# A change to a kernel

A Trainium2 kernel in raw Bass. Each change is traced through the code before it is run; then its result is given, and at the end why.

## The inputs

From the reference program:

~~~python
D_MODEL = 1024
BATCH = 1
SEQ = 1024
DEPTH = 2
DEC_BATCH = 8
DEC_SEQ = 4
PAST_LEN = 2048
PAGE_SIZE = 128
D_MIX = D_MODEL
H_A = 4
W_A = (3 * D_MIX) // 8
DV_A = W_A // H_A
DK_A = DV_A // 2
CHUNK_A = 128
POOL_WINDOWS = (2, 4, 8, 16)
G_B = 4
W_B = D_MIX // 4
CG_B = W_B // G_B
POOL_HIST = 15
DH_C = 64
W_C = D_MIX - W_A - W_B
H_C = W_C // DH_C
Q_BLOCK = 128
D_FF = 4 * D_MODEL
EPS = 1e-6
FGATE_BIAS_C = 3.0
IN_SIZES = (H_A * DK_A, H_A * DK_A, W_A, H_A, H_A, W_A, W_B, W_C, W_C, W_C, H_C)
N_IN = H_A * DK_A * 2 + W_A * 2 + H_A * 2 + W_B + W_C * 3 + H_C
kernel_name = "hymba_mlstm_pool_fox_decode_step"
_drawn_inputs = setup_inputs
def setup_inputs(seed: int = 0) -> dict:
    key = jax.random.key(seed)
    ks = jax.random.split(key, 26)
    f32 = jnp.float32
    def nrm(k, shape, s):
        return jax.random.normal(k, shape, f32) * s
    n_pages = PAST_LEN // PAGE_SIZE
    n_phys = (5 * DEC_BATCH * n_pages + 3) // 4
    page_table = jax.random.permutation(ks[0], n_phys)[:DEC_BATCH * n_pages].reshape(DEC_BATCH, n_pages).astype(jnp.int32)
    off_fa = col_offset(4)
    off_fc = col_offset(10)
    gate_off = jnp.zeros((N_IN,), f32)
    gate_off = gate_off.at[off_fa:off_fa + H_A].set(jnp.linspace(3.0, 6.0, H_A))
    gate_off = gate_off.at[off_fc:off_fc + H_C].set(FGATE_BIAS_C)
    return {
        "x_prompt": nrm(ks[1], (BATCH, SEQ, D_MODEL), 1.0),
        "x_sample": nrm(ks[2], (DEC_BATCH, DEC_SEQ, D_MODEL), 1.0),
        "c_prompt": nrm(ks[3], (BATCH, D_MODEL), 1.0),
        "c_sample": nrm(ks[4], (DEC_BATCH, D_MODEL), 1.0),
        "cache_k": nrm(ks[5], (DEPTH, n_phys, PAGE_SIZE, H_C, DH_C), 1.0),
        "cache_v": nrm(ks[6], (DEPTH, n_phys, PAGE_SIZE, H_C, DH_C), 1.0),
        "cache_logf": jax.nn.log_sigmoid(nrm(ks[7], (DEPTH, n_phys, PAGE_SIZE, H_C), 1.0) + FGATE_BIAS_C),
        "page_table": page_table,
        "state_C": nrm(ks[8], (DEPTH, DEC_BATCH, H_A, DV_A, DK_A), 0.1),
        "state_n": nrm(ks[9], (DEPTH, DEC_BATCH, H_A, DK_A), 0.1),
        "state_m": nrm(ks[10], (DEPTH, DEC_BATCH, H_A), 0.5),
        "state_pool": nrm(ks[11], (DEPTH, DEC_BATCH, POOL_HIST, W_B), 1.0),
        "w_ada": nrm(ks[12], (DEPTH, D_MODEL, 6 * D_MODEL), 0.5 * D_MODEL ** -0.5),
        "b_ada": nrm(ks[13], (DEPTH, 6 * D_MODEL), 0.02),
        "g_norm1": 1.0 + nrm(ks[14], (DEPTH, D_MODEL), 0.05),
        "g_norm2": 1.0 + nrm(ks[15], (DEPTH, D_MODEL), 0.05),
        "w_in": nrm(ks[16], (DEPTH, D_MODEL, N_IN), D_MODEL ** -0.5),
        "b_in": nrm(ks[17], (DEPTH, N_IN), 0.02) + gate_off[None, :],
        "g_head_a": 1.0 + nrm(ks[18], (DEPTH, H_A, DV_A), 0.05),
        "w_pool": nrm(ks[19], (DEPTH, G_B, CG_B, CG_B), CG_B ** -0.5),
        "s_pool": 1.0 + nrm(ks[20], (DEPTH, W_B), 0.1),
        "w_out": nrm(ks[21], (DEPTH, D_MIX, D_MODEL), D_MIX ** -0.5),
        "w_up": nrm(ks[22], (DEPTH, D_MODEL, D_FF), D_MODEL ** -0.5),
        "w_down": nrm(ks[23], (DEPTH, D_FF, D_MODEL), D_FF ** -0.5),
        "g_final": 1.0 + nrm(ks[24], (D_MODEL,), 0.05),
    }
def setup_inputs(seed=0):
    import zlib
    import numpy as np
    out = dict(_drawn_inputs(seed))
    spreads = {}
    factors = {'cache_logf': 4.945, 'g_head_a': 8.0, 's_pool': 3.16}
    for name, (base, spread) in spreads.items():
        noise = np.random.default_rng([zlib.crc32(name.encode()), seed]).standard_normal(out[name].shape)
        drawn = base * np.exp(spread * noise) if base else spread * noise
        out[name] = __import__('jax').numpy.asarray(drawn.astype(out[name].dtype))
    for name, factor in factors.items():
        out[name] = (out[name] * factor).astype(out[name].dtype)
    return out
~~~

## The kernel

This version passes the check below. Parts that the changes do not touch are left out, as marked.

~~~python
import numpy as np
import concourse.bass as bass
from concourse import mybir
from concourse.alu_op_type import AluOpType as ALU
F32, F32R, I32, BF16 = mybir.dt.float32, mybir.dt.float32r, mybir.dt.int32, mybir.dt.bfloat16
ACT = mybir.ActivationFunctionType
AXX = mybir.AxisListType.X
P = 128
LAYERS, DM, DFF = 2, 1024, 4096
SEQ, NB, NT = 1024, 8, 4
NS = NB * NT
TOK = SEQ + NS
NCH, CW = 3, TOK // 3
KT = DM // P
# ... lines 15 to 24 left out
QA, KA, VA, GT, OA, U, QC, KC, VC, NF = 0, 2, 4, 7, 8, 11, 13, 16, 19, 22
# ... lines 26 to 38 left out
def trunk(nc, xT, cT, consts, suffix, params, g_final, w_first, first_params, w_ada, next_params, w_in, w_out, w_ff, state, hist, kv, lfT, pages,
# ... lines 40 to 51 left out
    ROW = TOK * 4
# ... lines 53 to 67 left out
    F = tile("F", [P, NF, TOK], F0)
# ... lines 69 to 71 left out
    raw = [tile(f"raw{s}", [P, KT, P], W0 + 4096 * s) for s in range(2)]
    whi = [tile(f"whi{s}", [P, KT, P], W0 + 4096 * (2 + s), F32R) for s in range(2)]
    wlo = [tile(f"wlo{s}", [P, KT, P], W0 + 4096 * (4 + s), F32R) for s in range(2)]
# ... lines 75 to 86 left out
    def sem(name):
        if name not in named:
            named[name] = nc.alloc_semaphore(name)
            sems.append(named[name])
        return named[name]
# ... lines 92 to 110 left out
    sq_last = [tile(f"square_last{s}", [P, TOK], F0 + (13 + s) * ROW) for s in range(2)]
    ss = tile("squares", [P, TOK], F0 + 12 * ROW)
# ... lines 113 to 119 left out
    SUMS = ("squared", "added")
    ROOTS = ("summed", "rooted", "inverted", "spread")
    HALVES = ("chain", "few", "scaled", "modded", "high", "low")
    def norm(name, parts):
        return {n: sem(f"{name}_{n}") for n in parts}
    def square(act, N, j, total, parts):
        if j >= 3:
            act.wait_ge(N["added"], j - 2)
        nc.scalar.activation(total[:] if j == 0 else parts[j % 2][:], x[:, j, :], ACT.Square).then_inc(N["squared"], 1)
    def add_square(dve, N, j, total, parts):
        if j == 0 or j == KT - 1:
            return
        dve.wait_ge(N["squared"], j + 1)
        if j >= 2:
            dve.wait_ge(N["added"], j - 1)
        nc.vector.tensor_tensor(total[:], total[:], parts[j % 2][:], ALU.add).then_inc(N["added"], 1)
    i_norm = norm("start", SUMS)
    i_in, i_x, i_con, i_cond, i_sig, i_cs = (sem(f"start_{n}") for n in ("loaded", "rows_in", "constants", "conditions", "sigmoid", "silu"))
    i_seg, i_scan, i_off, i_sum, i_out, i_suf = (sem(f"start_{n}") for n in ("segments", "scanned", "offsets", "sums", "sums_out", "suffix"))
    i_g = [sem(f"start_gathered{l}") for l in range(LAYERS)]
    a_loaded = [sem(f"start_ada{s}") for s in range(4)]
    a_done, a_taken, a_folded, a_moved, a_padded = (sem(f"start_ada_{n}") for n in ("done", "taken", "folded", "moved", "padded"))
    pages_n = lfT.shape[0] // LAYERS
    HP = HC * PG
    Glf = [tile(f"Glf{l}", [P, HC, PG], aH0 + 4 * HP * l) for l in range(LAYERS)]
    seg = tile("seg", [P, HC, PG], aH0 + 4 * HP * LAYERS)
    suf = tile("suf", [P, P], aH0 + 4 * HP * (LAYERS + 1))
# ... lines 147 to 160 left out
    def spread_roots(pe, N):
        pe.wait_ge(N["inverted"], 1)
        for half in range(2):
            for g in (half, 2 + half):
                r = slice(32 * g, 32 * g + 32)
                last = nc.tensor.matmul(PS[:, 6 + g // 2, NQ * half:NQ * (half + 1)], con[r, CONST["head"]][:, 0:P], rr[r, 0:NQ],
                                        start=True, stop=True, skip_group_check=True)
            if half == 0:
# ... lines 169 to 171 left out
            pe.wait_ge(N["spread"], half + 1)
# ... lines 173 to 183 left out
    def scale_rows(dve, N, sc, sh):
        link = chain_on(dve, N["chain"])
        def lower_half(k):
            dve.wait_ge(N["high"], k + 1)
            nc.vector.tensor_tensor(aL[:, k, 0:SEQ], plain[k % 4][:], aH[:, k, 0:SEQ].bitcast(F32), ALU.subtract).then_inc(N["low"], 1)
        def sample_columns():
# ... lines 190 to 195 left out
            link(nc.vector.tensor_copy(aH[:, :, SEQ:TOK], few[:]))
            nc.vector.tensor_tensor(aL[:, :, SEQ:TOK], few[:], aH[:, :, SEQ:TOK].bitcast(F32), ALU.subtract).then_inc(N["few"], 1)
        for k in range(KT):
# ... lines 199 to 205 stand in the diff
        lower_half(KT - 2)
        lower_half(KT - 1)
    def stream(name, source, spot=lambda n: n % 2, home=lambda n: (whi[n % 2], wlo[n % 2]), freed=lambda n: NCH * (n - 1) if n >= 2 else 0, landed_before=0):
        loaded = [sem(f"{name}_loaded{i}") for i in range(2)]
        s = {n: sem(f"{name}_{n}") for n in ("high", "split", "done", "room", "used")}
        def landed(n):
            return 16 * sum(spot(i) == spot(n) for i in range(landed_before, n + 1))
        def load(sp, n):
# ... lines 214 to 216 left out
            sp.dma_start(raw[spot(n)][:], source(n).rearrange("a p k n -> (a p) k n")).then_inc(loaded[spot(n)], 16)
        def split_high(pool, n):
            pool.wait_ge(loaded[spot(n)], landed(n))
            if freed(n):
                pool.wait_ge(s["done"], freed(n))
            nc.gpsimd.tensor_copy(home(n)[0][:], raw[spot(n)][:]).then_inc(s["high"], 1)
        def split_low(dve, n):
            wh, wl = home(n)
            dve.wait_ge(s["high"], n + 1)
            nc.vector.tensor_tensor(wl[:], raw[spot(n)][:], wh[:].bitcast(F32), ALU.subtract).then_inc(s["split"], 1)
        return s, load, split_high, split_low
    def part_product(p, part, k, high, low, home=None):
        wh, wl = home or (whi[p], wlo[p])
# ... lines 230 to 235 left out
        for part in range(NCH):
# ... lines 237 to 284 left out
    BLOCKS = 2 * KT // 2
    first = len(sems)
    i_norm.update(norm("norm1", ROOTS))
# ... lines 288 to 294 stand in the diff
        def _(sp):
# ... lines 296 to 301 stand in the diff
                for q in range(4):
                    sp.dma_start(past_sums[l, 8 * q:8 * q + HC].rearrange("h b (n s) -> (b n) h s", s=PG), Glf[l][q::4]).then_inc(i_out, 16)
            sp.dma_start(cs[:], cT).then_inc(i_cond, 16)
            with nc.allow_non_contiguous_dma(reason="one page a partition"):
                sp.dma_start(pcol[:], pages.rearrange("a n -> n a")).then_inc(i_cond, 16)
            ada(0)
# ... lines 308 to 328 stand in the diff
                sums_out(l)
            sp.dma_start(gfin[:], g_final).then_inc(i_in, 16)
# ... lines 331 to 334 left out
        def _(pool):
# ... lines 336 to 338 left out
            for l in range(LAYERS):
                pool.indirect_dma_start(out=Glf[l][:].rearrange("p h n -> p (h n)"), out_offset=None, in_=lfT,
                                        in_offset=bass.IndirectOffsetOnAxis(ap=pcol[:], axis=0),
# ... lines 342 to 345 left out
        def _(act):
            act.wait_ge(i_cond, 32)
            nc.scalar.activation(sig[:], cs[:].rearrange("p a b -> p (a b)"), ACT.Sigmoid).then_inc(i_sig, 1)
            for i in range(BLOCKS):
                act.wait_ge(a_done, i + 1)
                if i >= 2:
                    act.wait_ge(a_folded, i - 1)
# ... lines 353 to 362 stand in the diff
                pe.wait_ge(a_loaded[i % 4], 16 * (i // 4) + 16)
                if i >= 2:
# ... lines 365 to 380 left out
            def offsets(l):
                if l == 0:
                    pe.wait_ge(i_suf, 16)
                pe.wait_ge(i_scan, l + 1)
                nc.tensor.matmul(PS[:, 4, 8 * l:8 * l + HC], suf[:], Glf[l][:, :, PG - 1], start=True, stop=True).then_inc(i_off, 1)
            pe.wait_ge(a_padded, 2)
            for i in range(BLOCKS):
# ... lines 388 to 394 left out
                if i == SUMMED_AT:
                    pe.wait_ge(i_norm["added"], KT - 2)
                    pe.wait_ge(i_norm["squared"], KT)
                    sum_squares(pe, i_norm, ss, sq_last[(KT - 1) % 2])
                if i == SPREAD_AT:
                    spread_roots(pe, i_norm)
            fold(BLOCKS - 1)
        @block.vector
        def _(dve):
# ... lines 404 to 418 left out
            for i in range(BLOCKS):
# ... lines 420 to 424 left out
                if i in OFFSETS_AT:
                    l = OFFSETS_AT[i]
# ... lines 427 to 441 stand in the diff
            dve.wait_ge(a_padded, 3)
            dve.wait_ge(i_w["split"], 2)
# ... lines 444 to 460 left out
    def phase_norm(S, N, first, dest, sc, sh):
# ... lines 462 to 474 left out
        def spread(pe, ph):
            w = WIDE[ph] // 4
            pe.wait_ge(N["inverted"], first + ph + 1)
            for half in range(2):
# ... lines 479 to 483 left out
                pe.wait_ge(N["spread"], 2 * (first + ph) + half + 1)
# ... lines 485 to 502 left out
        def low(dve, ph, k):
            dve.wait_ge(N["high"], KT * (first + ph) + k + 1)
            r = prompt(ph)
            nc.vector.scalar_tensor_tensor(dl[:, k, r], buffer(ph, k)[:, 0:tokens(ph)], mod[:, sh + k, 0:1], dh[:, k, r].bitcast(F32),
                                           ALU.add, ALU.subtract).then_inc(N["low"], 1)
        def samples(dve, link):
# ... lines 509 to 516 left out
            nc.vector.tensor_tensor(dl[:, :, SEQ:TOK], few_[:], dh[:, :, SEQ:TOK].bitcast(F32), ALU.subtract).then_inc(N["few"], 1)
# ... lines 518 to 528 left out
    NPAN = len(ORDER)
# ... lines 530 to 561 left out
    def projection(l):
        begun = l > 0
        s, load, split_high, split_low = stream("in", lambda n: w_in[l * NPAN + n:l * NPAN + n + 1], spot=lambda n: n % 2 if n < 6 else 0,
# ... lines 565 to 567 left out
        biased, spilled, gated, zeroed, par_loaded = (sem(f"in_{n}") for n in ("biased", "spilled", "gated", "zeroed", "parameters"))
        logs_done, rows_done, exped, turned_rows, cols_done = (sem(f"rows_{n}") for n in ("logs", "ready", "exp", "turned", "columns"))
        row_store, pool_load, pool_store, late_load, late_store = (sem(f"in_{n}") for n in ("rows_out", "history", "pool_out", "state", "late_out"))
        averaged, pooled, mixed_pool, tails = (sem(f"pool_{n}") for n in ("averaged", "product", "moved", "tails"))
        names = ("query", "scores", "maxima", "clipped", "exp", "masked", "weighted", "out", "decay", "scaled", "values", "valued",
                 "keys", "update", "state", "moved", "squares", "rooted", "normal", "heads", "joined")
        S = {n: sem(f"unit_{n}") for n in names}
        chain = sem("in_chain")
        cached, cacheable = sem("in_values_moved"), sem("in_values_turned")
# ... lines 577 to 580 left out
        ada_loaded = [sem(f"ada_loaded{i}") for i in range(3)]
        ada_rows, ada_taken, ada_folded, ada_moved, ada_clean = (sem(f"ada_{n}") for n in ("rows", "taken", "folded", "moved", "clean"))
# ... lines 583 to 596 left out
        with nc.Block() as block:
            @block.sync
            def _(sp):
                if begun:
                    sp.dma_start(par[:], params[bass.ds(l, 1)].rearrange("a p n -> (a p) n")).then_inc(par_loaded, 16)
                sp.dma_start(x_spill, x[:]).then_inc(spilled, 16)
                with nc.allow_non_contiguous_dma(reason="rows of 15"):
                    for j in range(2):
                        sp.dma_start(ext[:, j, :, 0:HIST], hist[bass.ds(l, 1), :, j].rearrange("a p b n -> (a p) b n")).then_inc(pool_load, 16)
# ... lines 606 to 609 left out
                for n in range(2, NPAN):
# ... lines 611 to 613 left out
                    for g in loads_at.get(n, ()):
                        for i in groups[g][1]:
                            load_ada(i)
                    if n == 8:
                        sp.wait_ge(rows_done, 2)
                        sp.dma_start(o_lf[bass.ds(l, 1)].rearrange("a p n -> (a p) n"), LC[0:HC, :]).then_inc(row_store, 16)
                        sp.dma_start(o_m[bass.ds(l, 1)].rearrange("a p n -> (a p) n"), mtrow[0:HA, SEQ - 1:SEQ]).then_inc(row_store, 16)
                        with nc.allow_non_contiguous_dma(reason="32 values"):
                            sp.dma_start(o_ms[bass.ds(l, 1)].rearrange("a p n -> (a p) n"), sam(mtrow)[:, :, NT - 1]).then_inc(row_store, 16)
                        sp.wait_ge(tails, 1)
                        sp.dma_start(o_pool[bass.ds(l, 1)].rearrange("a p b n -> (a p) b n"), tail[:]).then_inc(pool_store, 16)
                        for j in range(2):
                            sp.dma_start(o_pools[bass.ds(l, 1), :, j].rearrange("a p b n -> (a p) b n"), ext[:, j, :, NT:NT + HIST]).then_inc(pool_store, 16)
                sp.wait_ge(S["query"], CH + 1)
                sp.wait_ge(S["scaled"], CH + 1)
                sp.dma_start(C0[:], state[bass.ds(l, 1)].rearrange("a p b n -> (a p) b n")).then_inc(late_load, 16)
                sp.wait_ge(S["state"], CH)
                for e in range(2):
                    sp.dma_start(o_C[bass.ds(l, 1), 64 * e:64 * e + 64].rearrange("a p b n -> (a p) b n"),
                                 CT[64 * e:64 * e + 64].rearrange("p (b e) n -> p b e n", e=2)[:, :, e]).then_inc(late_store, 16)
                sp.wait_ge(s["room"], NCH * 18)
                sp.dma_start(o_k[bass.ds(l, 1)].rearrange("a p b n -> (a p) b n"), F[:, KC:KC + 3, :]).then_inc(late_store, 16)
# ... lines 636 to 643 stand in the diff
                    ch, n = UNITS[u]
                    pool.wait_ge(S["exp"], u + 1)
                    v_ = E[u % 2][0:n, :].rearrange("p (h t) -> p h t", h=HA)[:, :, 0:n]
# ... lines 647 to 655 left out
                split_high(pool, 2)
# ... lines 657 to 659 left out
                nc.gpsimd.tensor_copy(F[32:32 + HA, GT, :], F[96:96 + HA, QA, :]).then_inc(gated, 1)
                pool.wait_ge(gated, 1)
                nc.gpsimd.tensor_copy(F[0:HA, GT, :], F[32:32 + HA, QA, :]).then_inc(gated, 1)
                pool.wait_ge(gated, 2)
                pool.wait_ge(s["room"], 2 * NCH)
                nc.gpsimd.tensor_copy(F[64:64 + HC, GT, :], F[32:32 + HC, QA + 1, :]).then_inc(gated, 1)
                pool.wait_ge(gated, 3)
                for n in range(3, START):
                    split_high(pool, n)
# ... lines 669 to 675 left out
                split_high(pool, START)
                for n in range(START, NPAN):
                    if n + 1 < NPAN:
                        split_high(pool, n + 1)
# ... lines 680 to 872 left out
            def _(act):
# ... lines 874 to 884 left out
                def pool_moved(j):
                    act.wait_ge(pooled, j + 1)
                    nc.scalar.activation(three(F[:, U + j, :]), PS[:, 3:6, 0:CW], ACT.Identity, scale=par[:, PARAM["pool"]][:, j:j + 1]).then_inc(mixed_pool, 1)
# ... lines 888 to 943 left out
                for n in range(2, NPAN):
# ... lines 945 to 949 left out
                    if n == 14:
                        act.wait_ge(row_store, 48)
# ... lines 952 to 992 left out
            def _(dve):
# ... lines 994 to 1008 left out
                def maxima():
# ... lines 1010 to 1022 left out
                    nc.vector.tensor_tensor(w[:, SEQ:TOK].rearrange("p (b t) -> p b t", b=NB), sam(R3), end(sam(Mrow), NB, NT),
                                            ALU.subtract).then_inc(rows_done, 1)
# ... lines 1025 to 1027 left out
                    nc.vector.tensor_tensor(sam(arow), per_token(m0), sam(Mrow), ALU.subtract).then_inc(rows_done, 1)
# ... lines 1029 to 1033 left out
                def averages(j):
                    if j == 0:
# ... lines 1036 to 1039 left out
                        nc.vector.tensor_copy(tail[:], F[:, U:U + 2, SEQ - HIST:SEQ]).then_inc(tails, 1)
# ... lines 1041 to 1240 left out
    KVp = [tile(f"KVp{i}", [P, 2 * HC * DH], a) for i, a in enumerate(kv0)]
# ... lines 1242 to 1265 left out
    NU = len(units)
    chunks = lambda u: units[u][1] // 4 + 1
    LAST = 3 * NB - 1
    assert LAST + 2 == NU + 1
    slots = []
    def slot_table():
        def take(key, owner):
            slots.append((key, owner))
        for i in range(NU + 2):
            if i < NU and i % CH == 0:
# ... lines 1276 to 1286 stand in the diff
            if i >= 2:
                take(("mixed", i - 2), "act")
            if i == 0:
# ... lines 1290 to 1297 stand in the diff
    index = {key: i for i, (key, _) in enumerate(slots)}
    emptied = [sum(o == owner for _, o in slots[:i + 1]) for i, (_, owner) in enumerate(slots)]
    bank = {key: 4 + i % 4 for i, (key, _) in enumerate(slots)}
    piece = {}
    for u in range(NU):
        for e in range(2):
            for a in range(chunks(u)):
                piece[u, e, a] = len(piece)
    piece_user = [u for u, e, a in piece]
    def attention(l):
# ... lines 1308 to 1313 stand in the diff
        def is_full(eng, key):
            eng.wait_ge(S["filled"], index[key] + 1)
        def is_empty(eng, key):
# ... lines 1317 to 1321 left out
        with nc.Block() as block:
            @block.sync
            def _(sp):
                def sums_of(b):
                    rows = past_sums[bass.ds(l, 1), :, b].rearrange("a r (o n) -> (a r) o n", o=1).to_broadcast([32, NT, PAST // 4])
# ... lines 1327 to 1329 left out
                for i in range(NB * STEPS):
                    b, step = divmod(i, STEPS)
                    if step == 0 and b >= 3:
                        is_full(sp, ("past turned", b - 3))
                        sums_of(b)
                    if i >= RING:
                        sp.wait_ge(S["past_mixed"], i - RING + 1)
                    for q in range(GP):
                        n = b * PAGES + step * GP + q
                        page = sp.value_load(ptab[0:1, n:n + 1], min_val=0, max_val=kv.shape[1] - 1)
                        sp.dma_start(KVp[GP * (i % RING) + q][:], kv[bass.ds(l, 1), bass.ds(page, 1)].rearrange("a c p n -> (a c p) n"))\
# ... lines 1341 to 1347 stand in the diff
                nc.gpsimd.tensor_copy(future[:], c("tri")).then_inc(S["masks"], 1)
                nc.gpsimd.memset(Qb[:], 0.0).then_inc(S["zero"], 1)
# ... lines 1350 to 1353 left out
                for j in range(3):
                    for e in range(2):
                        r = hp(e)
                        h = 2 * j + e
                        nc.gpsimd.tensor_copy(Qb[r, :, j, h * NT:(h + 1) * NT], F[r, QC + j, SEQ:TOK].rearrange("p (b t) -> p b t", b=NB))\
# ... lines 1359 to 1366 left out
                for i in range(NU):
# ... lines 1368 to 1372 left out
                    b, part = divmod(i, 3)
# ... lines 1374 to 1376 left out
                    if part == 0:
                        pool.wait_ge(S["past_exp"], b + 1)
# ... lines 1379 to 1384 stand in the diff
                    for half in range(2):
                        for e in range(2):
                            key = ("forget", j, e, half)
                            has_room(pe, key)
                            nc.tensor.matmul(PS[:, bank[key], :], con[0:HC, CONST["head"]][:, (2 * j + e) * P:(2 * j + e + 1) * P],
                                             F[0:HC, GT, half * 512:(half + 1) * 512], start=True, stop=True).then_inc(S["filled"], 1)
                def query_key(i):
# ... lines 1392 to 1395 left out
                    for half in range(qb // 4 + 1):
                        m = min(512, n - 512 * half)
                        for e in range(2):
                            nc.tensor.matmul(PS[:, 2 * e + half, 0:m], F[hp(e), QC + j, qb * P:(qb + 1) * P],
                                             F[hp(e), KC + j, 512 * half:512 * half + m], start=True, stop=half < qb // 4)
# ... lines 1401 to 1404 left out
                def turn(u):
                    for e in range(2):
                        pe.wait_ge(S["scaled"], 2 * u + e + 1)
                        for a in range(chunks(u)):
                            key = ("turned", u, e, a)
# ... lines 1410 to 1413 left out
                def mixed(u):
                    j, qb = units[u]
                    key = ("mixed", u)
# ... lines 1417 to 1459 left out
                def past_mixed(b):
                    key = ("past mixed", b)
                    has_room(pe, key)
                    is_empty(pe, ("past turned", b))
                    for step in range(STEPS):
                        i = b * STEPS + step
                        for q in range(GP):
                            last = nc.tensor.matmul(PS[32 * q:32 * q + 32, bank[key], 0:HC * DH], PTs[b % 2][:, step, 32 * q:32 * q + 32],
                                                    KVp[GP * (i % RING) + q][:, HC * DH:2 * HC * DH], start=step == 0,
                                                    stop=step == STEPS - 1 and q < GP - 1, skip_group_check=True)
                        last.then_inc(S["past_mixed"], 1)
                    is_empty(pe, ("new turned", b))
                    nc.tensor.matmul(PS[96:128, bank[key], 0:HC * DH], PTn[b % 2][:, 96:128], vC[0:NS, CH, :], start=False, stop=True,
                                     skip_group_check=True).then_inc(S["filled"], 1)
# ... lines 1474 to 1494 left out
                for i in range(NU + 2):
                    if i < NU:
# ... lines 1497 to 1505 stand in the diff
                        mixed(i - 2)
                    if i == 0:
# ... lines 1508 to 1515 stand in the diff
                        turn_weights()
                    if i == LAST + 2:
                        pick()
            def turned_copy(eng, copy, name, u):
                for e in range(2):
                    for a in range(chunks(u)):
                        key = ("turned", u, e, a)
                        if slots[index[key]][1] == name:
                            is_full(eng, key)
                            at_ = piece[u, e, a]
                            if at_ >= 6:
                                is_full(eng, ("mixed", piece_user[at_ - 6]))
                            m = min(4, units[u][1] + 1 - 4 * a)
                            copy(PT[at_ % 6][:, 0:m, :], PS[:, bank[key], 0:m * P].rearrange("p (k n) -> p k n", k=m)).then_inc(S[name], 1)
            @block.vector
            def _(dve):
                link = chain_on(dve, S["chain"])
                def forget(j):
# ... lines 1534 to 1539 stand in the diff
                def lows(i):
                    j, qb = units[i]
                    n = (qb + 1) * P
                    for e in range(2):
# ... lines 1544 to 1546 left out
                        if i >= 2:
                            is_full(dve, ("turned", i - 2, e, chunks(i - 2) - 1))
# ... lines 1549 to 1552 left out
                def new():
                    key = ("new",)
                    is_full(dve, key)
# ... lines 1556 to 1561 left out
                def scores(b):
                    key = ("scores", b)
                    is_full(dve, key)
# ... lines 1565 to 1570 left out
                def past_mixed(b):
                    key = ("past mixed", b)
                    is_full(dve, key)
                    if b:
                        dve.wait_ge(S["selected"], b)
                    mask = c("own").rearrange("p (h o) -> p h o", o=1).to_broadcast([P, HC, DH])
                    nc.vector.tensor_tensor(picked[:], PS[:, bank[key], 0:HC * DH].rearrange("p (h d) -> p h d", h=HC), mask, ALU.mult)\
                        .then_inc(S["dve"], 1)
                    is_empty(dve, key)
                    nc.vector.tensor_reduce(OsB[:, b, :], picked[:].rearrange("p h d -> p d h"), axis=AXX, op=ALU.add).then_inc(S["selected"], 1)
                def gather_stats():
                    key = ("stats",)
                    is_full(dve, key)
# ... lines 1584 to 1586 left out
                    nc.vector.tensor_tensor(four(share[:]), wide_top, four(both[:, 0, :]), ALU.subtract).then_inc(S["gap"], 1)
# ... lines 1588 to 1592 left out
                def pick_weights():
                    key = ("weights",)
                    is_full(dve, key)
# ... lines 1596 to 1600 left out
                def picked_out():
                    key = ("picked",)
                    is_full(dve, key)
                    link(nc.vector.tensor_copy(F[:, QC:QC + 3, SEQ:TOK].rearrange("p j (b t) -> p j b t", b=NB),
                                               PS[:, bank[key], 0:12 * NB].rearrange("p (b j t) -> p j b t", b=NB, j=3)))
                four = lambda a: a.rearrange("p (q r) -> p q r", q=4)
                wide_top = top[:].rearrange("p (o r) -> p o r", o=1).to_broadcast([NB, 4, 32])
                for i in range(NU + 2):
                    if i < NU:
# ... lines 1610 to 1632 stand in the diff
                copy = lambda out, in_: nc.scalar.activation(out, in_, ACT.Copy)
                def forget(j):
# ... lines 1635 to 1640 stand in the diff
                def exps(i):
                    n = (units[i][1] + 1) * P
                    for e in range(2):
# ... lines 1644 to 1646 left out
                def mixed(u):
                    j, qb = units[u]
                    key = ("mixed", u)
                    is_full(act, key)
                    copy(F[:, QC + j, qb * P:(qb + 1) * P], PS[:, bank[key], 0:P]).then_inc(S["act"], 1)
# ... lines 1652 to 1656 left out
                def past_turned(b):
                    key = ("past turned", b)
                    is_full(act, key)
                    if b >= 2:
                        is_full(act, ("past mixed", b - 2))
                    copy(PTs[b % 2][:], PS[:, bank[key], :].rearrange("p (k n) -> p k n", k=GP)).then_inc(S["act"], 1)
                    key = ("new turned", b)
                    is_full(act, key)
                    copy(PTn[b % 2][:], PS[0:NS, bank[key], 0:P]).then_inc(S["act"], 1)
                for i in range(NU + 2):
                    if i < NU:
# ... lines 1668 to 1670 left out
                    if 1 <= i <= NU:
                        turned_copy(act, copy, "act", i - 1)
                    b, part = divmod(i, 3)
# ... lines 1674 to 1682 left out
    def out_and_mlp(l):
# ... lines 1684 to 1710 left out
        s, load, split_high, split_low = stream("ff", lambda n: w_out[l * KT + n:l * KT + n + 1] if n < KT else
# ... lines 1712 to 1715 left out
        reload, high, late_high, mixed, chain, residual, stored = (sem(f"out_{n}") for n in
# ... lines 1717 to 1721 left out
        ada_single = sem("ada_loaded_single")
        ada_rows, ada_taken, ada_folded, ada_moved, ada_clean, nxt_loaded = (sem(f"ada_{n}") for n in ("rows", "taken", "folded", "moved", "clean", "next"))
# ... lines 1724 to 1729 left out
        with nc.Block() as block:
# ... lines 1731 to 1754 left out
                            sp.dma_start(y[:, k, COLS[ph]], out_rows[:, k, COLS[ph]]).then_inc(stored, 16)
                    sp.wait_ge(stored, 32 * KT)
            @block.gpsimd
# ... lines 1758 to 1765 stand in the diff
                    split_high(pool, part + 1)
                for n in range(4, KT):
                    split_high(pool, n)
                for n in range(KT, AHEAD):
                    split_high(pool, n)
            @block.tensor
            def _(pe):
# ... lines 1773 to 1786 left out
                def third(n, part, operands, tile_ready=None, half=None):
                    for k in range(KT):
# ... lines 1789 to 1791 left out
                        if half and k == 4:
                            half()
# ... lines 1794 to 1832 left out
                by_phases(0, (hH, hL), lambda part, k: pe.wait_ge(mixed, KT * part + k + 1))
# ... lines 1834 to 1862 left out
            def _(act):
# ... lines 1864 to 1905 left out
                for k in range(KT):
                    nc.scalar.activation(hH[:, k, cut(0)], F[:, MIX[k], cut(0)], ACT.Copy).then_inc(high, 1)
# ... lines 1908 to 1927 left out
            def _(dve):
# ... lines 1929 to 1941 left out
                def mix_low(part, k):
# ... lines 1943 to 1946 left out
                    nc.vector.tensor_tensor(hL[:, k, cut(part)], F[:, MIX[k], cut(part)], hH[:, k, cut(part)].bitcast(F32), ALU.subtract).then_inc(mixed, 1)
# ... lines 1948 to 1963 left out
                def add_part(run, ph, j):
# ... lines 1965 to 1972 left out
                    nc.vector.tensor_tensor(t, t, S[f"square{j % 2}"][:, 0:WIDE[ph]], ALU.add).then_inc(N["added"], 1)
# ... lines 1974 to 1980 left out
                def by_phases(run):
# ... lines 1982 to 1984 left out
                    for ph in range(2):
                        for j in range(KT):
                            beside = tiles_beside.get(j, ()) if ph else ()
                            if ph and j == 1:
                                invert(dve, 0)
                            if ph and not final:
                                for k in tiles_beside.get(j - 1, ()):
# ... lines 1992 to 1997 left out
                            if ph == 0:
# ... lines 1999 to 2001 left out
                                if j + 2 < KT:
                                    split_low(dve, START_OF[run] + j + 2)
                            if ph and j in (1, 2) and not final:
                                split_low(dve, START_OF[run] + KT + j - 1)
                    if not final:
# ... lines 2007 to 2014 stand in the diff
                dve.sem_inc(s["used"], KT)
                mid[3](dve, 1)
                mid[7](dve, link)
                for g in range(FF_GROUPS):
                    for j in range(KT):
# ... lines 2020 to 2022 left out
                        if n == KT:
                            split_low(dve, n + 2)
# ... lines 2025 to 2027 left out
                        nc.vector.tensor_tensor(aL[:, j, :], t, aH[:, j, :].bitcast(F32), ALU.subtract).then_inc(s["used"], 1)
                        if n > KT:
                            split_low(dve, n + 2)
                    if g < last_group:
                        for j in range(KT):
# ... lines 2033 to 2037 left out
                            split_low(dve, n + 2)
# ... lines 2039 to 2187 left out
~~~

## The check

Each version is built for the chip and then run in the instruction-level simulator with its race detector on. The run must end, and the outputs must be finite and agree with the reference within bounds. A version can fail by a data race, a semaphore race, a deadlock, NaN or inf, wrong values, a read of memory that it has not written, or a refusal by the build. The simulator fills memory that was never written with NaN and refuses most reads of bytes that still belong to an earlier tile. The race detector takes semaphore waits and drains, with what follows from them, as order. Queue order serves between TensorE's matmuls and transposes, except in the row-tile case below; on another engine it does not order a compute instruction's write after an earlier compute instruction's read, whatever the distance. It also counts as data races, when nothing orders them, two engines on one PSUM bank and 32-partition quadrant, reads included; two matmuls from different row tiles of one tiling mode into one bank and quadrant; and two Pool instructions in which different Q7 cores both read or both write the same 16 partitions, the cores being counted from each operand's start partition. A wait on an engine's compute instruction covers its earlier compute instructions. Most reads of SBUF or PSUM bytes last written under another tensor's name are refused, padding included.

## Change 1, to the kernel above

~~~diff
--- before.py
+++ after.py
@@ -199,7 +199,7 @@
             if k >= 4:
                 dve.wait_ge(N["low"], k - 3)
             nc.vector.tensor_tensor(two(plain[k % 4][:]), two(x[:, k, 0:SEQ]), PS[:, 6:8, :], ALU.mult).then_inc(N["scaled"], 1)
-            if k == 1:
+            if k == 0:
                 sample_columns()
             if k >= 2:
                 lower_half(k - 2)
@@ -288,7 +288,8 @@
     i_par = sem("in_parameters")
     i_w, first_load, first_high, first_low = stream("in", lambda n: w_in[n:n + 1])
     TURN = [BLOCKS // 2 + i for i in range(BLOCKS // 2)] + list(range(BLOCKS // 2))
-    SUMMED_AT, SPREAD_AT = 6, 7
+    SUMMED_AT, SPREAD_AT = 5, 6
+    squared_after = {1: (0, 1, 2, 3), 2: (4, 5), 3: (6, 7)}
     OFFSETS_AT = {2: 0, 3: 1}
     with nc.Block() as block:
         @block.sync
@@ -296,6 +297,7 @@
             def ada(i):
                 if i >= 4:
                     sp.wait_ge(a_done, i - 3)
+                    sp.wait_ge(a_loaded[(i - 2) % 4], 16 * ((i - 2) // 4 + 1))
                 sp.dma_start(wada[i % 4][:], w_first[TURN[i]]).then_inc(a_loaded[i % 4], 16)
             def sums_out(l):
                 sp.wait_ge(i_sum, l + 1)
@@ -308,21 +310,28 @@
             sp.dma_start(con[:], consts).then_inc(i_con, 16)
             sp.dma_start(nxt[:], first_params).then_inc(i_con, 16)
             ada(1)
-            for half in range(2):
+            sp.dma_start(suf[:], suffix).then_inc(i_suf, 16)
+            def rows_in(half):
                 k = slice(KT // 2 * half, KT // 2 * (half + 1))
                 sp.dma_start(x[:, k, :], xT[:, k, :]).then_inc(i_x, 16)
-            sp.dma_start(suf[:], suffix).then_inc(i_suf, 16)
+            sp.wait_ge(a_loaded[0], 16)
+            rows_in(0)
+            sp.wait_ge(a_loaded[1], 16)
             ada(2)
+            sp.wait_ge(i_x, 16)
+            rows_in(1)
+            sp.wait_ge(a_loaded[2], 16)
             ada(3)
+            sp.wait_ge(i_x, 32)
             sp.wait_ge(i_seg, 3)
             for l in range(LAYERS):
                 for q in range(4):
                     sp.dma_start(past_sums[l, 8 * q + HC:8 * q + 8].rearrange("r b n -> r (b n)"), none[:]).then_inc(i_out, 16)
             ada(4)
             ada(5)
+            first_load(sp, 0)
             ada(6)
-            for n in range(2):
-                first_load(sp, n)
+            first_load(sp, 1)
             ada(7)
             sp.dma_start(par[:], params[0]).then_inc(i_par, 16)
             for l in range(LAYERS):
@@ -353,10 +362,9 @@
                 nc.scalar.activation(first_rows[i % 2][:], PS[:, i % 2, 0:256], ACT.Copy).then_inc(a_taken, 1)
                 if i == SUMMED_AT:
                     root(act, i_norm)
-                if 2 <= i <= 5:
-                    act.wait_ge(i_x, 16 if i <= 3 else 32)
-                    for j in (2 * i - 4, 2 * i - 3):
-                        square(act, i_norm, j, ss, sq_last)
+                for j in squared_after.get(i, ()):
+                    act.wait_ge(i_x, 16 if j < KT // 2 else 32)
+                    square(act, i_norm, j, ss, sq_last)
         @block.tensor
         def _(pe):
             def rows(i):
@@ -427,15 +435,15 @@
                     dve.wait_ge(i_off, l + 1)
                     o = PS[:, 4, 8 * l:8 * l + HC].rearrange("p (h o) -> p h o", o=1).to_broadcast([P, HC, PG])
                     nc.vector.tensor_tensor(Glf[l][:], Glf[l][:], o, ALU.add).then_inc(i_sum, 1)
-                if 2 <= i <= 5:
-                    for j in (2 * i - 4, 2 * i - 3):
-                        add_square(dve, i_norm, j, ss, sq_last)
+                for j in squared_after.get(i + 1, ()):
+                    add_square(dve, i_norm, j, ss, sq_last)
                 if i == BLOCKS // 2 - 1:
                     dve.wait_ge(a_moved, BLOCKS // 2)
                     scale_and_gain(SC1, nxt[:, NEXT["g1"]]).then_inc(a_padded, 1)
-                if i == SUMMED_AT:
+                if i == SUMMED_AT - 1:
                     dve.wait_ge(i_norm["rooted"], 1)
                     nc.vector.reciprocal(rr[:], rr[:]).then_inc(i_norm["inverted"], 1)
+                if i == BLOCKS - 2:
                     for n in range(2):
                         first_low(dve, n)
             dve.wait_ge(a_moved, BLOCKS)
@@ -636,8 +644,8 @@
                 sp.wait_ge(S["state"], CH + 1)
                 sp.dma_start(o_Cs[bass.ds(l, 1)].rearrange("a p b n -> (a p) b n"), C0[:]).then_inc(late_store, 16)
                 sp.wait_ge(s["room"], NCH * NPAN)
-                sp.dma_start(o_v[bass.ds(l, 1)].rearrange("a p b n -> (a p) b n"), F[:, VC:VC + 3, :]).then_inc(late_store, 16)
-                sp.wait_ge(late_store, 80)
+                sp.dma_start(o_v[bass.ds(l, 1)].rearrange("a p b n -> (a p) b n"), F[:, VC:VC + 3, :]).then_inc(row_store, 16)
+                sp.wait_ge(late_store, 64)
             @block.gpsimd
             def _(pool):
                 def mask(u):
@@ -1276,11 +1284,13 @@
                 for half in range(2):
                     for e in range(2):
                         take(("forget", i // CH, e, half), "act" if e else "dve")
+            b, part = divmod(i, 3)
+            if b < NB and part == 2:
+                take(("past mixed", b), "dve")
             if 1 <= i <= NU:
                 for e in range(2):
                     for a in range(chunks(i - 1)):
                         take(("turned", i - 1, e, a), "act" if (a + e) % 2 == 0 else "dve")
-            b, part = divmod(i, 3)
             if b < NB and part == 1:
                 take(("past turned", b), "act")
                 take(("new turned", b), "act")
@@ -1290,8 +1300,6 @@
                 take(("new",), "dve")
             if b < NB and part == 0:
                 take(("scores", b), "dve")
-            if b < NB and part == 1:
-                take(("past mixed", b), "dve")
             if i >= LAST:
                 take((("stats",), ("weights",), ("picked",))[i - LAST], "dve")
     slot_table()
@@ -1308,6 +1316,8 @@
         names = ("filled", "act", "dve", "qk", "low", "exp", "shares", "scaled", "chain", "zero", "query", "cumulated", "fill", "min", "past_exp", "pad",
                  "past_mixed", "gap", "share", "weights", "selected", "masks")
         S = {n: sem(f"fox_{n}") for n in names}
+        values_out = sem("in_rows_out")
+        out_loaded, out_high, out_split = [sem(f"ff_loaded{n}") for n in range(2)], sem("ff_high"), sem("ff_split")
         lfl = [sem(f"fox_sums{i}") for i in range(3)]
         kvl = [sem(f"fox_kv{i}") for i in range(RING)]
         hp = lambda e: slice(64 * e, 64 * e + 64)
@@ -1341,7 +1351,7 @@
                             .then_inc(kvl[i % RING], 16)
                 is_full(sp, ("turned", NU - 2, 1, chunks(NU - 2) - 1))
                 for n in range(2):
-                    sp.dma_start(raw[n][:], w_out[bass.ds(l * KT + n, 1)].rearrange("a p k n -> (a p) k n")).then_inc(sem(f"ff_loaded{n}"), 16)
+                    sp.dma_start(raw[n][:], w_out[l * KT + n]).then_inc(out_loaded[n], 16)
             @block.gpsimd
             def _(pool):
                 nc.gpsimd.tensor_copy(one_hot[:], ident).then_inc(S["masks"], 1)
@@ -1379,6 +1389,10 @@
                         nc.gpsimd.tensor_copy(PN[:, b, NT * b:NT * b + NT], LFb[b % 3][:, QW - NT:QW]).then_inc(S["pad"], 1)
                     if part == 1 and b + 1 < NB:
                         fill(b + 1)
+                for n in range(2):
+                    pool.wait_ge(out_loaded[n], 16)
+                    is_full(pool, ("turned", NU - 1, n, chunks(NU - 1) - 1))
+                    nc.gpsimd.tensor_copy(whi[n][:], raw[n][:]).then_inc(out_high, 1)
             @block.tensor
             def _(pe):
                 def forget(j):
@@ -1497,9 +1511,11 @@
                         if i % CH == 0:
                             forget(i // CH)
                         query_key(i)
+                    b, part = divmod(i, 3)
+                    if b < NB and part == 2:
+                        past_mixed(b)
                     if 1 <= i <= NU:
                         turn(i - 1)
-                    b, part = divmod(i, 3)
                     if b < NB and part == 1:
                         past_turned(b)
                     if i >= 2:
@@ -1508,8 +1524,6 @@
                         new()
                     if b < NB and part == 0:
                         scores(b)
-                    if b < NB and part == 1:
-                        past_mixed(b)
                     if i == LAST:
                         turn_stats()
                     if i == LAST + 1:
@@ -1534,6 +1548,8 @@
                     for half in range(2):
                         key = ("forget", j, 0, half)
                         is_full(dve, key)
+                        if j == 0 and half == 0:
+                            dve.wait_ge(values_out, 64)
                         if j and half == 0:
                             dve.wait_ge(S["low"], 2 * CH * j)
                         nc.vector.tensor_copy(Fb[:, 0, half * 512:(half + 1) * 512], PS[:, bank[key], :]).then_inc(S["dve"], 1)
@@ -1610,23 +1626,26 @@
                         if i % CH == 0:
                             forget(i // CH)
                         lows(i)
+                    b, part = divmod(i, 3)
+                    if b < NB and part == 2:
+                        past_mixed(b)
                     if 1 <= i <= NU:
                         turned_copy(dve, nc.vector.tensor_copy, "dve", i - 1)
                     if i < NU:
                         dve.wait_ge(S["exp"], 2 * i + 2)
                         nc.vector.reciprocal(sums[:, i % 4, :], sums[:, i % 4, :]).then_inc(S["shares"], 1)
-                    b, part = divmod(i, 3)
                     if i == 0:
                         new()
                     if b < NB and part == 0:
                         scores(b)
-                    if b < NB and part == 1:
-                        past_mixed(b)
                     if i == LAST:
                         gather_stats()
                     if i == LAST + 1:
                         pick_weights()
                     if i == LAST + 2:
+                        is_full(dve, ("mixed", max(u for at_, u in enumerate(piece_user) if at_ % 6 < 2)))
+                        dve.wait_ge(out_high, 1)
+                        nc.vector.tensor_tensor(wlo[0][:], raw[0][:], whi[0][:].bitcast(F32), ALU.subtract).then_inc(out_split, 1)
                         picked_out()
             @block.scalar
             def _(act):
@@ -1635,6 +1654,8 @@
                     for half in range(2):
                         key = ("forget", j, 1, half)
                         is_full(act, key)
+                        if j == 0 and half == 0:
+                            act.wait_ge(values_out, 64)
                         if j and half == 0:
                             act.wait_ge(S["low"], 2 * CH * j)
                         copy(Fb[:, 1, half * 512:(half + 1) * 512], PS[:, bank[key], :]).then_inc(S["act"], 1)
@@ -1758,8 +1779,6 @@
             def _(pool):
                 def mix_high(part, k):
                     nc.gpsimd.tensor_copy(hH[:, k, cut(part)], F[:, MIX[k], cut(part)]).then_inc(late_high, 1)
-                split_high(pool, 0)
-                split_high(pool, 1)
                 for part in range(1, NCH):
                     for k in range(KT):
                         mix_high(part, k)
@@ -2007,8 +2026,8 @@
                         low(dve, 0, KT - 1)
                 for k in range(KT):
                     mix_low(0, k)
-                    if k < 2:
-                        split_low(dve, k)
+                    if k == 3:
+                        split_low(dve, 1)
                 for k in range(KT):
                     mix_low(1, k)
                 by_phases(0)
~~~

### Trace

1. Hunks in order.
 - scale_rows: `sample_columns()` moves from k=1 to k=0.
 - Start block: SUMMED_AT/SPREAD_AT become 5/6 and `squared_after` appears. SP loads are reordered and chained on `a_loaded` and `i_x`. ACT squares, DVE adds and the reciprocal move earlier.
 - Projection: the o_v store counts on `row_store`; the `late_store` wait becomes 64.
 - Attention: the ("past mixed", b) slot moves from part 1 to part 2, ahead of "turned", in the table, PE and DVE.
 - Attention: new handles on in_rows_out, ff_loaded, ff_high and ff_split. Pool fills whi[0..1], DVE fills wlo[0], and the first Fb writes wait for 64.
 - out_and_mlp: Pool splits 0 and 1 are removed; DVE keeps only `split_low(dve, 1)`, at k=3.

2. scale_rows. Does `sample_columns` at k=0 need something from k=1? Its visible end uses `few`, aH[:, :, SEQ:TOK] and aL[:, :, SEQ:TOK], columns disjoint from `lower_half`'s 0:SEQ. Its opening lines are left out. The visible part has no operand made by the k=1 product.

3. Start, SP. ada(4) needs a_done 1 and a_loaded[2] ≥ 16; ada(5) a_done 2 and a_loaded[3] ≥ 16; ada(6) a_done 3 and a_loaded[0] ≥ 32, fed by ada(4); ada(7) a_done 4 and a_loaded[1] ≥ 32, fed by ada(5). Each awaited DMA was issued earlier on SP. `i_x`: the second half is issued only after `sp.wait_ge(i_x, 16)`, so ACT's 16 can only mean the first half. This matters because two DMAs in flight on one semaphore can fill each other's count, as the Trainium skill's page on DMA says.

4. Start, squares. BLOCKS=8. ACT i=1 copies the rows (a_taken 2), then squares 0 to 3; square 3 waits for added ≥ 1. DVE i=0 adds j=1 at squared 2, j=2 at squared 3 with added 1, and j=3 at squared 4 with added 2. Could ACT and DVE wait on each other? Add 1 needs only squares 0 and 1, which precede ACT's wait. i=2: square 4 waits for added 2, square 5 for 3; DVE i=1 adds 4 and 5. i=3: squares 6 and 7 wait for added 4 and 5; DVE i=2 adds 6, making added 6 = KT-2, the value PE awaits. parts[j%2] is rewritten only after add j-2, which `added >= j-2` states.

5. Do those waits block PE? The final `fold(BLOCKS - 1)` indicates that fold(i-1) runs in trip i. ACT i=3 needs a_done 4 and a_folded 2. DVE i=2 needs offsets(0), issued in PE i=2, then square 6. Rows(3) needs a free row bank, released by a_taken 2, which ACT gives before its i=1 squares. No circle appears in the printed lines; i_scan's producer is left out.

6. Roots. PE i=5 sums after added 6 and squared 8; ACT i=5 has a_done 6 and runs root. DVE i=4 waits for rooted 1, and its own move needs only fold(4). PE i=6 spreads after inverted. ACT gives a_taken 6 before root, so fold(5) is not behind DVE's wait. `first_low` stays at i=6, the former SUMMED_AT, so that position is unchanged.

7. late_store: o_C gives 2×16, o_k 16, o_Cs 16, total 64, which matches. row_store: 48 from three stores, then 16 from o_v. Can o_v satisfy ACT's 48 at n=14 in place of another store? o_v is issued after `s["room"]` reaches NCH * NPAN, the count for all panels, while ACT's wait sits at panel 14. An early substitution is not visible.

8. The o_v DMA may now run into attention, reading F[:, VC:VC+3]. Fb's first writers wait for values_out 64 on both DVE and ACT. Are other attention tiles over those rows? The addresses are left out. The clearing of semaphores is also left out; the earlier code already carried ff_loaded0/1 from attention into out_and_mlp and the "in" stream from the start block into projection, so names do cross blocks. Whether in_rows_out does stays unproved.

9. Slot order. Table at trip i: forget, past mixed (part 2), turned, past/new turned (part 1), mixed, new, scores, stats. PE issues forget, query_key, past_mixed, turn, past_turned, mixed, new, scores. DVE empties forget, past mixed, turned, new, scores. All agree; ACT's own sequence of slots is unaltered.

10. Deadlock at i=3b+2? PE past_mixed(b) waits for past turned and new turned, emptied by ACT in trip 3b+1, and for the slot four back, a turned piece of the previous trip. DVE reaches past_mixed after lows(i), whose query_key PE has already issued. A turn of four pieces after it reuses the past-mixed bank on the fourth; DVE empties that bank before its turned copies. First trip b=0, i=2; last b=7, i=23=LAST, ahead of stats. KVp: scores(b+1) is at i=3b+3, after past_mixed(b) released the ring. PTs: ACT waits for past mixed b-2. All closed.

11. New writes. raw[n] holds 8×128×4 = 4096 bytes, already loaded after turned(NU-2) is full. whi[0] and whi[1] wait for the last turned piece of NU-1 for e=0 and e=1. That suits a score buffer of two 4096-byte halves per parity, unit 23 odd, lying over whi; the layout itself is unseen. PT pieces are 2048 bytes in fp32, so wlo[0] would cover two, matching `at_ % 6 < 2` with a wait for the last mixed that used them. Pool and DVE use SBUF operands only, so the copy and the subtract are legal.

12. Does the tail stall? out_high needs raw DMAs that wait for turned(22), then turned(23) at PE i=24. DVE at i=25 waits for a mixed that PE issues without needing DVE's split. Then `picked_out` runs. No loop.

13. Counts in out_and_mlp: ff_high enters at 2, so Pool's next split 2 makes 3. ff_split enters at 1 and `split_low(dve, 1)` makes 2, waiting for high ≥ 2. PE's second weight tile can wait until k=3 of part 0; those mix_low steps come ahead of it without depending on that product in the printed lines.

14. `w_out[l * KT + n]` drops the leading axis; `begun = l > 0` picks Python branches, so l is an integer and the view keeps p, k, n.

15. No fault follows from the printed lines. The riskiest access is Fb over the value rows while o_v still reads them, closed by `dve.wait_ge(values_out, 64)` and its ACT twin, provided no other tile lies there. The forecast is a pass, with hidden overlap or semaphore clearing as the remaining doubt.

Verdict before the run: it passes the check (chance of passing: 70 in 100).

### Result

The version passed the check. It also gave the right result on a Trainium2 chip.

## Why change 1 passed

A near version failed with a semaphore race:

~~~text
SemaphoreRace: SP (I-138) waits for semaphore $103 start_rows_in >= 16, which can be met by SP (I-134) (incremented it to 16) and also by SP (I-136) (incremented it to 32): on hardware the wait may pass after either.
~~~

From that version to this one:

~~~diff
--- before.py
+++ after.py
@@ -312,12 +312,16 @@
             ada(1)
             sp.dma_start(suf[:], suffix).then_inc(i_suf, 16)
-            for half in range(2):
+            def rows_in(half):
                 k = slice(KT // 2 * half, KT // 2 * (half + 1))
-                sp.wait_ge(a_loaded[half], 16)
                 sp.dma_start(x[:, k, :], xT[:, k, :]).then_inc(i_x, 16)
+            sp.wait_ge(a_loaded[0], 16)
+            rows_in(0)
+            sp.wait_ge(a_loaded[1], 16)
+            ada(2)
             sp.wait_ge(i_x, 16)
-            ada(2)
+            rows_in(1)
+            sp.wait_ge(a_loaded[2], 16)
+            ada(3)
             sp.wait_ge(i_x, 32)
-            ada(3)
             sp.wait_ge(i_seg, 3)
             for l in range(LAYERS):
~~~

The place that the near version broke is the sync queue's use of `i_x` for the two halves of the input rows. In the near version both `sp.dma_start(x[:, k, :], xT[:, k, :]).then_inc(i_x, 16)` were issued before `sp.wait_ge(i_x, 16)`; only `a_loaded[half]` stood between them. The message names the result: the wait of I-138 for `start_rows_in >= 16` can be met by I-134 (to 16) or by I-136 (to 32).

In this version `sp.wait_ge(i_x, 16)` stands before `rows_in(1)`, so when 16 is reached the second half has not been issued. The activation queue's wait for 16, guarding squares 0 to 3, therefore means the first half, and its 32 means both.

The rule is in the message, and the DMA page of the Trainium skill supports it: two DMAs in flight on one semaphore can fill each other's count, because engines finish independently. No chip run of the near version is shown.

The other new overlap, the value store still reading `F[:, VC:VC + 3, :]` during attention, is held by `dve.wait_ge(values_out, 64)` and the same wait on the activation queue: 48 from three earlier stores plus 16.

The trace in hindsight. Step 3 decided it: the second half "is issued only after `sp.wait_ge(i_x, 16)`", which is exactly the line order the near version lacked. Step 10 errs in one detail: NU is 24 over three head pairs, so CH is 8, and at i = 8 (b = 2) the four forget slots stand directly before past mixed in the table. The slot four back is then `("forget", 1, 0, 0)` of the same trip, not a turned piece of the previous one. DVE empties it in `forget(1)` ahead of `past_mixed(2)`, so the step's conclusion stands. Recounted: `late_store` 32 + 16 + 16 = 64, `row_store` 48 + 16 = 64, KT - 2 = 6 adds.

Steps 2, 5, 8 and 11 rested partly on left-out lines: the opening of `sample_columns`, the order of `fold`, the addresses of `Fb` and the score buffers, and the clearing of semaphores. Step 13 also leaned on an unseen tensor wait. The pass settles these doubts for the simulator, and the right result on the chip shows no harm in that run.

To carry over. When several DMAs increment one semaphore and a wait names an intermediate count, check that the increment which would raise it further is ordered after that wait or after the increments that the wait counts.
